# A change to a kernel

A Trainium2 kernel in Tile. Each change is traced through the code before it is run; then its result is given, and at the end why.

## The inputs

From the reference program:

~~~python
D_MODEL = 1024
BATCH = 1
SEQ = 256
DEPTH = 2
HEAD_DIM = 64
ATT_HEADS = D_MODEL // 128
ATT_WIDTH = ATT_HEADS * HEAD_DIM
DILATED_CONFIGS = ((128, 1), (512, 4), (2048, 16))
BLOCK = 128
ROPE_THETA = 10000.0
RWKV_HEAD = 64
RWKV_HEADS = D_MODEL // 128
RWKV_WIDTH = RWKV_HEADS * RWKV_HEAD
DECAY_LORA = 64
AAA_LORA = 64
GATE_LORA = 128
RWKV_COLS = 3 * RWKV_WIDTH + DECAY_LORA + AAA_LORA + GATE_LORA
GMLP_CHUNK = 128
GMLP_GROUPS = 8
GMLP_WIDTH = D_MODEL // 2
GMLP_GROUP_DIM = GMLP_WIDTH // GMLP_GROUPS
N_BRANCH = 3
IN_COLS = 3 * ATT_WIDTH + RWKV_COLS + 2 * GMLP_WIDTH + N_BRANCH * D_MODEL
D_FF = 2816
CONV_WIDTH = 3
RMS_EPS = 1e-6
LN_EPS = 1e-5
GN_EPS = 64e-5
N_HEADS = 8
KV_HEADS = 2
GROUP = N_HEADS // KV_HEADS
Q_DIM = N_HEADS * HEAD_DIM
KV_DIM = KV_HEADS * HEAD_DIM
WINDOW = 128
NUM_BUCKETS = 32
MAX_DISTANCE = 128
CONV_DIM = 512
CONV_WIDTH_2 = 31
N_BRANCHES = 2
GATE_DIM = N_BRANCHES * D_MODEL
PLE_DIM = 256
NEG_INF = -1e9
def setup_inputs(seed=0):
    out = dict(first_inputs(seed))
    for name, value in second_inputs(seed + 1).items():
        if name != "x":
            out[name + "_2"] = value
    return out
def setup_inputs(seed=0):
    import zlib
    import numpy as np
    out = dict(_drawn_inputs(seed))
    spreads = {}
    factors = {'norm_mix': 3.244,
     'rwkv_w_up': 8.0,
     'rwkv_a0': 8.0,
     'rwkv_k_k': 6.893,
     'rwkv_k_a': 5.451,
     'rwkv_gn_w': 8.0,
     'rwkv_gn_b': 8.0,
     'gmlp_ln_g': 8.0,
     'gmlp_ln_b': 8.0,
     'gmlp_b_s': 6.561,
     'ffn_conv_b': 8.0,
     'rel_bias_2': 8.0,
     'norm_ffn1_2': 5.476,
     'norm_mix_2': 6.201,
     'q_norm_2': 8.0,
     'k_norm_2': 8.0,
     'sink_2': 8.0,
     'conv_b_2': 12.279,
     'conv_ln_g_2': 20.535,
     'conv_ln_b_2': 20.197,
     'norm_ffn2_2': 6.141,
     'norm_pe_2': 64.0}
    for name, (base, spread) in spreads.items():
        noise = np.random.default_rng([zlib.crc32(name.encode()), seed]).standard_normal(out[name].shape)
        drawn = base * np.exp(spread * noise) if base else spread * noise
        out[name] = __import__('jax').numpy.asarray(drawn.astype(out[name].dtype))
    for name, factor in factors.items():
        out[name] = (out[name] * factor).astype(out[name].dtype)
    return out
~~~

## The kernel

This version passes the check below. Parts that the changes do not touch are left out, as marked.

~~~python
from contextlib import ExitStack
import math
import numpy as np
import concourse.bass as bass
import concourse.tile as tile
from concourse import mybir
F32 = mybir.dt.float32
F32R = mybir.dt.float32r
AF = mybir.ActivationFunctionType
ALU = mybir.AluOpType
AX = mybir.AxisListType
PSUM = bass.MemoryType.PSUM
DRAM = bass.MemoryType.DRAM
MUL, ADD, SUB, MAX = ALU.mult, ALU.add, ALU.subtract, ALU.max
S = 256
D = 1024
NF = 22
DEPTH = 2
NT = 511
C1 = -0.5 * math.exp(-0.5)
ADA_EVERY = 0.67
ADA_BUFS = 2
PTAPS = 7
ADA_PE = 2
FILL = {("f", 0): ((0, 0), (0, 1)), ("f", 1): ((1, 0), (1, 1))}
PBANKS = (4, 2, 2)
PACE = (0.8, 1.5)
VA = {}
VB = {}
def _cols(table, spec):
    at = 0
    for name, n in spec:
        table[name] = at
        at += n
    return at
NVA = _cols(VA, [("norm_mix", 8), ("norm_ffn", 8), ("mu", 14), ("w0", 4), ("a0", 4), ("k_k", 4), ("k_a", 4),
                 ("r_k", 4), ("gn_w", 4), ("gn_b", 4), ("cw0", 22), ("cw1", 22), ("cw2", 22), ("cb", 22), ("ada", 48), ("ln_g", 4), ("ln_b", 4)])
NVB = _cols(VB, [("norm_ffn1", 8), ("norm_mix", 8), ("norm_ffn2", 8), ("norm_pe", 8), ("qn", 4), ("kn", 1),
                 ("cw", 124), ("cb", 4), ("lg", 4), ("lb", 4)])
CA = {}
NCA = _cols(CA, [("ident", 128), ("blk", 128), ("blk2", 2), ("smask", 128), ("lev", 384), ("eye", 64), ("scan", 256),
                 ("cos", 256), ("sin", 256), ("lnc", 384), ("causal", 128)])
class K:
    def __init__(self, tc, ctx, ins):
        self.tc, self.nc, self.ins = tc, tc.nc, ins
        E = ctx.enter_context
        self.const = E(tc.tile_pool(name="const", bufs=1))
        self.xp = E(tc.tile_pool(name="xp", bufs=1))
        self.hp = E(tc.tile_pool(name="hp", bufs=17))
        self.wk = E(tc.tile_pool(name="wk", bufs=5))
        self.pm = E(tc.tile_pool(name="pm", bufs=PBANKS[0], space=PSUM))
        self.pa = E(tc.tile_pool(name="pa", bufs=PBANKS[1], space=PSUM))
        self.pr = E(tc.tile_pool(name="pr", bufs=PBANKS[2], space=PSUM))
        self.dr = E(tc.tile_pool(name="dr", bufs=1, space=DRAM))
# ... lines 55 to 63 left out
        self.ones = self.const.tile([128, 128], F32, name="ones")
        nc.vector.memset(self.ones, 1.0 / D)
        self.cols = {}
        self.ca = self.const.tile([128, NCA], F32, name="ca")
    def load_ident(self):
        self.nc.scalar.dma_start(self.ca[:, :128], self.ins["ca"][:, :128])
    def load_consts(self):
        m = CA["cos"]
        self.nc.sync.dma_start(self.ca[:, 128:m], self.ins["ca"][:, 128:m])
        self.nc.sync.dma_start(self.ca[:, m:], self.ins["ca"][:, m:])
    def c(self, name, n):
        return self.ca[:, CA[name]:CA[name] + n]
    def k(self, value):
        if value not in self.cols:
            t = self.const.tile([128, 1], F32, name=f"k{len(self.cols)}")
            self.nc.vector.memset(t, value)
            self.cols[value] = t
        return self.cols[value]
    def nm(self, p="t"):
        self.n += 1
        return f"{p}{self.n}"
    def load_x(self):
        t = self.xp.tile([128, 8, S], F32, name="x")
        for i, e in enumerate((self.nc.sync, self.nc.scalar)):
            self.tc.keep_in_program_order(e.dma_start(t[:, 4 * i:4 * i + 4, :], self.ins["x"][:, 4 * i:4 * i + 4, :]))
        return [t[:, k, :] for k in range(8)]
    def tmp(self, n=512):
        if n <= S:
            return self.wk.tile([128, S], F32, tag="t1", name=self.nm("t"), bufs=8)[:, :n]
        return self.wk.tile([128, 512], F32, tag="t2", name=self.nm("t"), bufs=4)[:, :n]
    def h1(self):
        return self.hp.tile([128, S], F32, tag="h", name=self.nm("h"))
    def ps(self):
        return self.pm.tile([128, 512], F32, tag="mm", name=self.nm("ps"))
    def rec(self):
        return self.pr.tile([128, 512], F32, tag="rec", name=self.nm("rec"))
    def aux(self):
        return self.pa.tile([128, 512], F32, tag="aux", name=self.nm("aux"))
    def ring(self, kind):
        pools = [(p, n) for p, nr, ns in self.wps for n in [nr if kind == "raw" else ns] if n]
        order = [(p, n) for r in range(max(n for _, n in pools)) for p, n in pools if r < n]
        i = self.turn[kind]
        self.turn[kind] += 1
        return order[i % len(order)]
    def wload(self, src, n):
        nc = self.nc
        step = 1024 if n % 1024 == 0 else 768
        parts = []
        for a in range(0, n, step):
            m = min(n - a, step)
            p, b = self.ring("raw")
            raw = p.tile([128, 1024], F32, tag="raw", bufs=b, name=self.nm("raw"))
            nc.sync.dma_start(raw[:, :m], src[:, a:a + m])
            p, b = self.ring("split")
            hi = p.tile([128, 1024], F32R, tag="hi", bufs=b, name=self.nm("hi"))
            lo = p.tile([128, 1024], F32R, tag="lo", bufs=b, name=self.nm("lo"))
# ... lines 120 to 123 left out
        def get(c, w=128):
            i, o = c // step, c % step
            return parts[i][0][:, o:o + w], parts[i][1][:, o:o + w]
        return get
    def run(self, products):
        for i, (out, a, b, kw) in enumerate(products):
            ins = self.nc.tensor.matmul(out, a, b, **kw)
            if i:
                self.tc.keep_in_program_order(ins)
    def tick(self, step=ADA_EVERY):
        self.due += step
        while self.due >= 1:
            self.due -= 1
            if self.bg:
                self.bg.pop(0)[1]()
    def need(self, key):
        while self.bg and self.bg[0][0] <= key:
            self.bg.pop(0)[1]()
        self.ada_flush()
    def ada_flush(self, keep=0):
        while len(self.ada_pend) > keep:
            self.ada_pend.pop(0)()
    def weights(self, pool, raw, split):
        self.wps.append((pool, raw, split))
    def mm3(self, ps, w, x, first, last):
        mm = self.nc.tensor.matmul
        mm(ps, w[0], x[0], start=first, stop=False)
        mm(ps, w[0], x[1], start=False, stop=False)
        mm(ps, w[1], x[0], start=False, stop=last)
    def fpair(self, w, x, kt, cols, ps=None):
        ps = self.ps() if ps is None else ps
        for i, c in enumerate(cols):
            for k in range(kt):
                self.mm3(ps[:, i * S:(i + 1) * S], w(c + k * 128), x[k], k == 0, k == kt - 1)
        return ps
    def fmulti(self, ws, x, kt, cols):
        ps = [[self.ps()[:, :S], self.aux()[:, :S]] for _ in ws]
        for k in range(kt):
            for w, p in zip(ws, ps):
                for i, c in enumerate(cols):
                    self.mm3(p[i], w(c + k * 128), x[k], k == 0, k == kt - 1)
        return ps
    def tpair(self, w, x, tt):
        ps = self.ps()
        mm = self.nc.tensor.matmul
        sl = slice(tt * 128, tt * 128 + 128)
        for k in range(8):
            h, l = w(k * 256, 256)
            mm(ps[:, :256], x[k][0][:, sl], h, start=k == 0, stop=False)
            mm(ps[:, :256], x[k][1][:, sl], h, start=False, stop=False)
            mm(ps[:, :256], x[k][0][:, sl], l, start=False, stop=k == 7)
        return ps
    def split(self, src, scale=None, pool=None, tag="h", **kw):
        nc = self.nc
        pool = pool or self.hp
        h = pool.tile([128, S], F32R, tag=tag, name=self.nm("h"), **kw)
        l = pool.tile([128, S], F32R, tag=tag, name=self.nm("l"), **kw)
        if scale is None:
            nc.scalar.copy(h, src)
            nc.vector.tensor_tensor(l, src, h, SUB)
        else:
            nc.scalar.activation(h, src, AF.Copy, scale=scale)
            nc.vector.scalar_tensor_tensor(l, src, scale, h, MUL, SUB)
        return h, l
    def mean_sq(self, x, scale=None, tail=False):
        nc = self.nc
        acc, last = None, None
        for k in range(8):
            sq = self.tmp(S)
            if scale is None:
                nc.scalar.square(sq, x[k])
            else:
                nc.scalar.activation(sq, x[k], AF.Square, scale=scale[:, k:k + 1])
            if k == 7 and tail:
                last = sq
                break
            if acc is not None:
                nc.vector.tensor_tensor(sq, acc, sq, ADD)
            acc = sq
        ps = self.aux()
        parts = [acc] if last is None else [acc, last]
        for t in range(2):
            for i, a in enumerate(parts):
                nc.tensor.matmul(ps[:, t:t + 1], a[:, t * 128:t * 128 + 128], self.ones[:, 0:1], start=i == 0, stop=i == len(parts) - 1)
        return ps[:, :2]
    def rms(self, x, spread=True, tail=False, both=False):
        r = self.inv_rms(self.mean_sq(x, None, tail))
        b = self.spread(r, spread)
        return (r, b) if both else b
    def inv_rms(self, ms):
        nc = self.nc
        r = self.wk.tile([128, 4], F32, tag="st", name=self.nm("rc"), bufs=4)[:, :2]
        nc.scalar.activation(r, ms, AF.Sqrt, bias=self.k(1e-6))
        nc.vector.reciprocal(r, r)
        return r
    def spread(self, r, copy=True):
        nc = self.nc
        ps = self.aux()
        for t in range(2):
            nc.tensor.matmul(ps[:, t * 128:t * 128 + 128], r[:, t:t + 1].to_broadcast([128, 128]), self.c("ident", 128), start=True, stop=True)
        if not copy:
            return ps[:, :S]
        o = self.wk.tile([128, S], F32, tag="rstd", name=self.nm("r"), bufs=2)
        nc.scalar.copy(o, ps[:, :S])
        return o
    def headsum(self, sq, n, ps=None):
        nc = self.nc
        ps = self.aux() if ps is None else ps
        for i in range(n):
            for t in range(2):
                o = (i * 2 + t) * 2
                nc.tensor.matmul(ps[:, o:o + 2], sq[:, i * S + t * 128:i * S + t * 128 + 128], self.c("blk2", 2), start=True, stop=True)
        return ps[:, :n * 4]
    def headback(self, r, i, ps):
        nc = self.nc
        for t in range(2):
            o = (i * 2 + t) * 2
            nc.tensor.matmul(ps[:, t * 128:t * 128 + 128], r[:, o * 64:o * 64 + 128], self.c("ident", 128), start=True, stop=True)
    def headrstd(self, sq, n, scale, eps, ps=None):
        nc = self.nc
        ps = self.headsum(sq, n, ps)
        m = n * 4
        v = self.wk.tile([128, 20], F32, tag="hr", name=self.nm("hv"), bufs=8)[:, :m]
        nc.vector.tensor_scalar(v, ps, scale, eps, MUL, ADD)
        r = self.wk.tile([128, 20], F32, tag="hr", name=self.nm("hr"), bufs=8)[:, :m]
        nc.scalar.sqrt(r, v)
        nc.vector.reciprocal(r, r)
        u = self.wk.tile([128, 20], F32, tag="hr", name=self.nm("hu"), bufs=8)[:, :m]
# ... lines 252 to 257 left out
class Order:
    def __init__(self, pace):
        self.pace = pace
        self.now = 0.0
        self.live = []
        self.done = set()
    def add(self, name, gen, delay=0.5):
        self.live.append([self.now + delay, len(self.live), name, gen])
    def _step(self, e):
        try:
            e[0] = max(e[0], self.now - 2.0) + self.pace * next(e[3])
        except StopIteration:
            self.live.remove(e)
            self.done.add(e[2])
    def advance(self, dt):
        self.now += dt
        while self.live:
            e = min(self.live, key=lambda q: q[0])
            if e[0] > self.now:
                break
            self._step(e)
    def finish(self, *names):
        while not all(n in self.done for n in names):
            e = min(self.live, key=lambda q: q[0])
            self.now = max(self.now, e[0])
            self._step(e)
def v3(t, a):
    return t.rearrange("p (a b) -> p a b", a=a)
def ada_task(G, l, f, mods, cact, pool):
    def run():
        nc = G.nc
        G.ada_flush(ADA_BUFS - 1)
        raw = pool.tile([128, D], F32, tag="adar", bufs=ADA_BUFS, name=G.nm("ada"))
        G.tc.keep_in_program_order(nc.sync.dma_start(raw, G.ins["w_ada"][l, f // 2, :, (f % 2) * D:(f % 2) * D + D]))
        def product():
            G.tc.keep_in_program_order(
                nc.vector.scalar_tensor_tensor(raw, raw, 1.0, cact, MUL, MUL, accum_out=mods[f // 8][:, f % 8:f % 8 + 1]))
        G.ada_pend.append(product)
    return run
class LayerA:
    def __init__(self, G, l, pool, cact, first=None, late=None, ccol=None):
        nc = G.nc
        self.G, self.l = G, l
        self.pool = p = pool
        self.vec = p.tile([128, NVA], F32, tag="vec", name=G.nm("vec"))
        (nc.sync if first is None else nc.scalar).dma_start(self.vec, G.ins["va"][l])
        self.mods = [p.tile([128, 8], F32, tag=f"mod{i}", name=G.nm("mod")) for i in range(6)]
        self.lora = p.tile([128, 2, 512], F32, tag="lora", name=G.nm("lora"), bufs=1)
        nc.gpsimd.memset(self.lora, 0.0)
        self.gup = p.tile([128, 512], F32, tag="gup", name=G.nm("gup"), bufs=1)
        if first is None:
            self.load_small()
        else:
            for k in range(8):
                for f in (8 + k, k):
                    raw = first.tile([128, D], F32, tag="ada", bufs=15, name=G.nm("raw"))
# ... lines 314 to 325 left out
    def load_small(self):
        G = self.G
        for i in range(2):
            G.nc.sync.dma_start(self.lora[64 * i:64 * i + 64, i, :], G.ins["lora"][self.l][64 * i:64 * i + 64, :])
        G.nc.sync.dma_start(self.gup, G.ins["g_up"][self.l])
    def col(self, name, i=0):
        return self.vec[:, VA[name] + i:VA[name] + i + 1]
    def cols(self, name, n):
        return self.vec[:, VA[name]:VA[name] + n]
def mod_cols(G, L, i, norm):
    nc = G.nc
    G.need((L.l, 24 * i + 15))
    sh = L.pool.tile([128, 8], F32, tag=f"sh{i}", name=G.nm("sh"))
    a = L.pool.tile([128, 8], F32, tag=f"am{i}", name=G.nm("am"))
    at = VA["ada"] + 24 * i
    for k in range(0, 8, 2):
        c = slice(k, k + 2)
        nc.vector.tensor_tensor(sh[:, c], L.mods[3 * i][:, c], L.vec[:, at + k:at + k + 2], ADD)
        nc.vector.tensor_tensor(a[:, c], L.mods[3 * i + 1][:, c], L.vec[:, at + 8 + k:at + 10 + k], ADD)
        nc.vector.scalar_tensor_tensor(a[:, c], a[:, c], 1.0, L.vec[:, VA[norm] + k:VA[norm] + k + 2], ADD, MUL)
    return a, sh
def gate_cols(G, L, i, factor):
    nc = G.nc
    G.need((L.l, 24 * i + 23))
    g = L.pool.tile([128, 8], F32, tag=f"gt{i}", name=G.nm("gt"))
    nc.vector.tensor_tensor(g, L.mods[3 * i + 2], L.vec[:, VA["ada"] + 24 * i + 16:VA["ada"] + 24 * i + 24], ADD)
    if factor != 1.0:
        nc.vector.tensor_scalar(g, g, factor, None, MUL)
    return g
def modulated(G, x, a, sh):
    nc = G.nc
    r, first = G.first_rms, G.first_rms is not None
    G.first_rms = None
# ... lines 359 to 361 left out
    for k in range(8):
# ... lines 363 to 367 left out
        else:
            nc.vector.scalar_tensor_tensor(t, x[k], a[:, k:k + 1], r, MUL, MUL)
            h, l = (G.hp.tile([128, S], F32R, tag="h", name=G.nm("h")) for _ in range(2))
# ... lines 371 to 374 left out
def halves(ps):
    return ps if isinstance(ps, list) else [ps[:, :S], ps[:, S:]]
def shifted(G, L, ps, ids, mp, tag, bufs):
    nc = G.nc
    z = mp.tile([128, 2, S], F32, tag=tag, name=G.nm("z"), bufs=bufs)
    for i, f in enumerate(ids):
        p = halves(ps)[i]
        nc.scalar.activation(z[:, i, :], p, AF.Copy, scale=L.omm[:, f:f + 1])
        nc.vector.scalar_tensor_tensor(z[:, i, 1:], p[:, :S - 1], L.col("mu", f), z[:, i, 1:], MUL, ADD)
    return z
BUFS = dict(P=1, iP=1, kkn=1, kp=1, BK=1, AR=2, bv=2, uv=8, SA=1, SR=2, BT=2, AT=1, Q=3, R=1, X=1, Y=1, ST=2, y=1)
def rwkv_pair(G, L, mp, p, zk, zr, zv, zwa, sg, out, O):
# ... lines 387 to 389 left out
    mm = nc.tensor.matmul
    act = nc.scalar.activation
    tt = nc.vector.tensor_tensor
    ts = nc.vector.tensor_scalar
    stt = nc.vector.scalar_tensor_tensor
    ident = G.c("ident", 128)
    def big(tag, shape):
        return mp.tile([128] + shape, F32, tag=tag, name=G.nm(tag), bufs=BUFS[tag])
    def ch(t):
        return t.rearrange("p (c j) -> p c j", j=64)
    def ch2(t):
        return t.rearrange("p (c t j) -> p c t j", t=2, j=64)
    th = G.tmp(S)
    ps = G.rec()
# ... lines 404 to 415 left out
    act(iP, th, AF.Exp, scale=-1.0)
# ... lines 417 to 423 left out
    rin = G.wk.tile([128, 20], F32, tag="hr", name=G.nm("rin"), bufs=8)[:, :4]
# ... lines 425 to 430 left out
    ps = G.rec()
# ... lines 432 to 436 left out
    act(kp, ag, AF.Identity, scale=L.kah[:, p:p + 1], bias=L.okah[:, p:p + 1])
# ... lines 438 to 441 left out
    BK = big("BK", [2, 4, 64])
# ... lines 443 to 445 left out
    AR = big("AR", [4, 2, 64])
# ... lines 447 to 451 left out
    Pe = G.wk.tile([128, 4], F32, tag="Pe", name=G.nm("Pe"), bufs=2)
# ... lines 453 to 456 left out
    ps = G.rec()
    rkb = mp.tile([128, 128], F32, tag="rkb", name=G.nm("rkb"), bufs=1)
# ... lines 459 to 464 left out
    UV = [big("uv", [128]) for _ in range(4)]
    ps = G.rec()
# ... lines 467 to 472 left out
    def stack(c):
        return BK[:, c // 2, 2 * (c % 2):2 * (c % 2) + 2, :]
    SA, SR = big("SA", [2, 4, 64]), big("SR", [2, 4, 64])
# ... lines 476 to 484 left out
    BT = big("BT", [4, 128])
    ps = G.rec()
# ... lines 487 to 490 left out
    WV = L.wz[p % 2]
    ps = G.rec()
# ... lines 493 to 500 left out
    AT = big("AT", [4, 64])
    at = AT.rearrange("p (t h) j -> p h t j", t=2)
    nc.vector.tensor_copy(at[64:128], SA[64:128, :, 0::2, :])
    nc.vector.tensor_copy(at[0:64], SA[0:64, :, 1::2, :])
    def lev(m):
        return G.ca[:, CA["lev"] + 64 * m:CA["lev"] + 64 * m + 64].unsqueeze(1).to_broadcast([128, 4, 64])
    yield 0.6
    Q = big("Q", [4, 64])
    tt(Q, AT, lev(0), MUL)
    tt(Q, Q, G.c("eye", 64).unsqueeze(1).to_broadcast([128, 4, 64]), ADD)
    for m in range(1, 6):
        yield 0.7
        R = big("R", [4, 64])
        nc.vector.transpose(R.rearrange("p a b -> p (a b)"), Q.rearrange("p a b -> p (a b)"))
        X = big("X", [4, 64])
        tt(X, AT, lev(m), MUL)
        yield 0.6
        ps = G.rec()
# ... lines 519 to 522 left out
        Y = big("Y", [S])
        nc.scalar.copy(Y, ps[:, :S])
        yield 0.5
        ps = G.rec()
# ... lines 527 to 532 left out
        Q = nQ
# ... lines 534 to 537 left out
    ST = None
    for c in range(4):
        bu = 64 if c % 2 == 0 else 0
        U = UV[c]
# ... lines 542 to 573 left out
        if c < 3:
            ST = nST
    ps = G.rec()
# ... lines 577 to 584 left out
    ps = G.rec()
# ... lines 586 to 589 left out
    ps = G.rec()
    mm(ps[:, :S], L.gup[:, p * 128:p * 128 + 128], sg, start=True, stop=True)
    yield 0.8
    o = mp.tile([128, S], F32, tag="yr", name=G.nm("yr"), bufs=4)
    stt(o, y, L.col("gn_b", p), ps[:, :S], ADD, MUL)
    out[p] = o
def rope(G, mp, ps):
    nc = G.nc
    tt = nc.vector.tensor_tensor
    rot = G.tmp()
    for q, s in ((0, 32), (32, 0), (64, 96), (96, 64)):
        nc.scalar.copy(rot[q:q + 32, :], ps[s:s + 32, :])
    qk = mp.tile([128, 512], F32, tag="qk", name=G.nm("qk"), bufs=2)
    tt(v3(qk, 2), v3(ps, 2), G.c("cos", S).unsqueeze(1).to_broadcast([128, 2, S]), MUL)
    tt(v3(rot, 2), v3(rot, 2), G.c("sin", S).unsqueeze(1).to_broadcast([128, 2, S]), MUL)
    tt(qk, qk, rot, ADD)
    return qk
def attention_a(G, mp, qk, V, pair, out, O):
# ... lines 608 to 610 left out
    mm = nc.tensor.matmul
    ident = G.c("ident", 128)
# ... lines 613 to 618 left out
    for sp in sps:
        sc = G.tmp(384)
        nc.vector.scalar_tensor_tensor(sc, sp[:, :384], 0.125, G.c("lnc", 384), MUL, ADD)
        st = G.wk.tile([128, 4], F32, tag="st", name=G.nm("st"), bufs=4)
# ... lines 623 to 648 left out
def mix_a(G, L, x, l, mp, pre, dbg=None):
    nc = G.nc
    mm = nc.tensor.matmul
    tt = nc.vector.tensor_tensor
    stt = nc.vector.scalar_tensor_tensor
# ... lines 654 to 658 left out
    L.omm = L.pool.tile([128, 14], F32, tag="omm", name=G.nm("omm"))
    nc.vector.tensor_scalar(L.omm, L.cols("mu", 14), -1.0, 1.0, MUL, ADD)
    L.half = L.pool.tile([128, 16], F32, tag="halfc", name=G.nm("halfc"))
    L.w0h, L.a0h, L.kah, L.okah = (L.half[:, 4 * i:4 * i + 4] for i in range(4))
# ... lines 663 to 666 left out
    L.lnb = L.pool.tile([128, 4], F32, tag="lnb", name=G.nm("lnb"))
    nc.vector.tensor_scalar(L.lnb, L.cols("ln_b", 4), float(D), None, MUL)
    def pair(i):
        return G.fpair(G.wload(w_in[l, i], 2048), h, 8, (0, 1024))
    L.wz = [mp.tile([128, 4, 128], F32, tag=f"wz{i}", name=G.nm("wz")) for i in range(2)]
    for t in L.wz:
        nc.gpsimd.memset(t, 0.0)
    O = Order(PACE[0])
# ... lines 675 to 680 left out
    act(sg, zgg, AF.Tanh, scale=0.5)
    nc.vector.tensor_scalar(sg, sg, 0.5, 0.5, MUL, ADD)
    yr, ya, yg = [None] * 4, [None] * 4, [None] * 4
    zkr, zv = {}, {}
    V = [mp.tile([128, 512], F32, tag="V", name=G.nm("V"), bufs=2) for _ in range(2)]
    gv = []
    gu = []
    def z_kr(p):
        zkr[p] = shifted(G, L, pair(6 + p) if p else first[1], (4 + p, p), mp, "zkr", 3)
        O.advance(cost)
    def z_v(j):
        z = shifted(G, L, first[2] if j == 0 and len(first) > 2 else pair(10 + j), (8 + 2 * j, 9 + 2 * j), mp, "zv", 1)
        zv[2 * j], zv[2 * j + 1] = z[:, 0, :], z[:, 1, :]
        O.advance(cost)
    def start(p):
        O.add(f"r{p}", rwkv_pair(G, L, mp, p, zkr[p][:, 0, :], zkr[p][:, 1, :], zv[p], zwa, sg, yr, O), 1.0)
    def values(i):
        w = G.wload(w_in[l, 4 + i], 2048)
        for t in range(2):
            ps = G.tpair(w, h, t)
            nc.scalar.copy(V[t][:, i * 256:i * 256 + 256], ps[:, :256])
            O.advance(cost / 2)
    def heads(i):
        qk = rope(G, mp, pair(i))
        O.add(f"a{i}", attention_a(G, mp, qk, V, i, ya, O), 2.5)
        O.advance(cost)
    def gmlp_v():
        gv.extend(mp.tile([128, 512], F32, tag="V", name=G.nm("gv"), bufs=2) for _ in range(2))
        for i in range(2):
            w = G.wload(w_in[l, 15 + i], 2048)
            for t in range(2):
                ps = G.tpair(w, h, t)
                act(gv[t][:, i * 256:i * 256 + 256], ps[:, :256], AF.Gelu_apprx_tanh)
                O.advance(cost / 2)
    def gmlp_u(i):
        u = mp.tile([128, 2, S], F32, tag="qk", name=G.nm("gu"), bufs=2)
        act(u, v3(pair(13 + i), 2), AF.Gelu_apprx_tanh)
        gu.append(u)
        O.advance(cost)
    def gmlp_bias():
        for w in wst:
            tt(w, w, G.c("causal", 128).unsqueeze(1).to_broadcast([128, 4, 128]), MUL)
        yield 1.5
        for p in range(4):
            ps = G.aux()
            G.run([(ps[64 * g:64 * g + 64, :128], G.ones[:, :64], wst[p // 2][:, 2 * (p % 2) + g, :], dict(start=True, stop=True)) for g in range(2)])
            yield 0.7
            stt(bsp[:, p, :], ps[:, :128], L.lnb[:, p:p + 1], bsp[:, p, :], MUL, ADD)
    def gmlp_norm(t):
        st = G.wk.tile([128, 6], F32, tag="bn", name=G.nm("bn"), bufs=2)
        nc.vector.bn_stats(st, gv[t])
        ag = G.wk.tile([128, 4], F32, tag="ag", name=G.nm("ag"), bufs=2)
        nc.vector.bn_aggr(ag[:, 0:2], st)
        yield 1.0
        act(ag[:, 2:3], ag[:, 1:2], AF.Sqrt, bias=G.k(1e-5))
        yield 0.5
        nc.vector.reciprocal(ag[:, 2:3], ag[:, 2:3])
        nc.vector.tensor_scalar(gv[t], gv[t], ag[:, 0:1], ag[:, 2:3], SUB, MUL)
    def gmlp_out():
        for p in range(4):
            ps = G.aux()
            for t in range(2):
                for g in range(2):
                    mm(ps[64 * g:64 * g + 64, t * 128:t * 128 + 128], gv[t][:, (2 * p + g) * 64:(2 * p + g) * 64 + 64],
                       wst[p // 2][:, 2 * (p % 2) + g, :], start=True, stop=True)
            yield 0.8
            s = G.tmp(S)
            stt(v3(s, 2), v3(ps[:, :S], 2), L.col("ln_g", p), bsp[:, p, :].unsqueeze(1).to_broadcast([128, 2, 128]), MUL, ADD)
            tt(s, s, gu[p // 2][:, p % 2, :], MUL)
            yg[p] = G.split(s, pool=mp, tag="ys", bufs=9)
    merged = [None] * 4
    def gates(n):
        out = []
        for dp in range(4):
            g = mp.tile([128, 512], F32, tag="gate", name=G.nm("gate"), bufs=4)
            act(g, pair(17 + 4 * n + dp), AF.Tanh, scale=0.5)
            out.append(g)
            O.advance(cost)
        return out
    def branch(n, y, gate):
        for dp in range(4):
            if dp % 2 == 0:
                w = G.wload(G.ins["w_branch"][l, n, dp // 2], 2048)
            ps = G.fpair(w, y, 4, ((dp % 2) * 1024, (dp % 2) * 1024 + 512))
            if merged[dp] is None:
                merged[dp] = mp.tile([128, 512], F32, tag="mg", name=G.nm("mg"), bufs=4)
                stt(merged[dp], gate[dp], 1.0, ps, ADD, MUL)
            else:
                stt(gate[dp], gate[dp], 1.0, ps, ADD, MUL)
                tt(merged[dp], merged[dp], gate[dp], ADD)
            O.advance(cost / 2)
# ... lines 772 to 781 left out
    bsp = mp.tile([128, 4, 128], F32, tag="bsp", name=G.nm("bsp"), bufs=1)
# ... lines 783 to 787 left out
    wst = [mp.tile([128, 2, S], F32, tag="zkr", name=G.nm("ws"), bufs=3).rearrange("p a (b j) -> p (a b) j", b=2) for _ in range(2)]
# ... lines 789 to 805 left out
    O.finish("go")
    branch(2, yg, gate)
    gate = gates(1)
    O.finish("r0", "r1", "r2", "r3")
# ... lines 810 to 816 left out
    for dp in range(4):
        w = G.wload(G.ins["w_out"][l, dp], 2048)
        for i in range(2):
            ps = G.ps()
            G.fpair(w, ms, 8, (1024 * i,), ps)
            o = x[2 * dp + i]
            stt(o, ps[:, :S], gt[:, 2 * dp + i:2 * dp + i + 1], x[2 * dp + i], MUL, ADD)
            out.append(o)
    if dbg:
        dbg(locals())
    return out
def down(G, s, w_out, x, evac):
    out = []
    for d in range(8):
        ps = G.ps()
        for c in range(2):
            w = G.wload(w_out[d, c], 11 * 128)
            for k in range(11):
                G.mm3(ps[:, :S], w(k * 128), s[c * 11 + k], c + k == 0, c == 1 and k == 10)
        o = x[d]
        evac(d, o, ps[:, :S])
        out.append(o)
    return out
def ffn_a(G, L, x, l, mp, hook):
    nc = G.nc
    stt = nc.vector.scalar_tensor_tensor
    am, sh = mod_cols(G, L, 1, "norm_ffn")
    h = modulated(G, x, am, sh)
# ... lines 845 to 847 left out
    for f in range(NF):
        if f == 8:
            hook()
        ps = first[f] if f < 2 else G.fpair(G.wload(G.ins["ffn_up"][l, f], 2048), h, 8, (0, 1024))
        a, g = halves(ps)
        t = G.tmp(S)
        nc.scalar.activation(t, a, AF.Identity, scale=L.col("cw2", f), bias=L.col("cb", f))
        stt(t[:, 1:], a[:, :S - 1], L.col("cw1", f), t[:, 1:], MUL, ADD)
        stt(t[:, 2:], a[:, :S - 2], L.col("cw0", f), t[:, 2:], MUL, ADD)
        nc.scalar.activation(t, t, AF.Gelu_apprx_tanh)
        nc.vector.tensor_tensor(t, t, g, MUL)
        s.append(G.split(t, pool=mp, tag="s", bufs=46))
    gt = gate_cols(G, L, 1, 1.0)
    return down(G, s, G.ins["ffn_down"][l], x, lambda d, o, ps: stt(o, ps, gt[:, d:d + 1], x[d], MUL, ADD))
class LayerB:
    def __init__(self, G, l, pool):
        nc = G.nc
        self.vec = pool.tile([128, NVB], F32, tag="vecb", name=G.nm("vec"))
        nc.sync.dma_start(self.vec, G.ins["vb"][l])
        self.sink = pool.tile([128, 8], F32, tag="sink", name=G.nm("sink"))
        nc.sync.dma_start(self.sink, G.ins["sink"][l].to_broadcast([128, 8]))
    def col(self, name, i=0):
        return self.vec[:, VB[name] + i:VB[name] + i + 1]
def norm_b(G, L, x, norm):
    xs = [G.split(x[k], L.col(norm, k)) for k in range(8)]
    return xs, G.rms(x)
def ffn_b(G, xs, r, x, w_in, w_out, mp):
# ... lines 875 to 878 left out
        ps = G.fpair(G.wload(w_in[f], 2048), xs, 8, (0, 1024))
# ... lines 880 to 884 left out
        s.append(G.split(sg, pool=mp, tag="s", bufs=46))
    return down(G, s, w_out, x, lambda d, o, ps: nc.vector.scalar_tensor_tensor(o, ps, 0.5, x[d], MUL, ADD))
def bias_rows(G, pool):
    nc = G.nc
    oh = pool.tile([128, 512], F32, tag="pj", name="onehot", bufs=5)[:33, :]
    nc.sync.dma_start(oh, G.ins["onehot"])
    rel = pool.tile([33, 8], F32, tag="rel", name="rel")
    nc.vector.memset(rel, -1e9)
    nc.sync.dma_start(rel[0:32, :], G.ins["rel_bias"])
    sk = G.dr.tile([128, 512], F32, name="skew")
    ps = G.aux()
    rel16 = pool.tile([33, 128], F32, tag="rel16", name="rel16")
    nc.vector.tensor_copy(v3(rel16, 16), rel.unsqueeze(1).to_broadcast([33, 16, 8]))
    nc.tensor.matmul(ps, rel16, oh, start=True, stop=True)
    t = pool.tile([128, 512], F32, tag="pj", name="ohb", bufs=5)
# ... lines 900 to 902 left out
def bias_table(G, pool, sk):
    bias = pool.tile([128, 8, 2, 256], F32, tag="bias", name="bias")
    for q in range(2):
        for a in range(0, 128, 16):
            src = bass.AP(tensor=sk.tensor, offset=sk.offset + 127 - a + (128 if q == 0 else 0), ap=[[8 * 512 - 1, 16], [512, 8], [1, 256]])
            G.nc.gpsimd.dma_start(bias[a:a + 16, :, q, :], src)
    return bias
def attention_b(G, mp, qn, kn, V, bias, sink, j, out, O):
    while j >= 2 and f"t{j - 2}" not in O.done:
        yield 0.5
    nc = G.nc
    mm = nc.tensor.matmul
    tt = nc.vector.tensor_tensor
    act = nc.scalar.activation
    ident = G.c("ident", 128)
    scs, pts = [], []
    sps = [G.aux() for _ in range(2)]
# ... lines 920 to 922 left out
    for kv in range(2):
        h = 4 * kv + j
        sp = sps[kv]
        sc = mp.tile([128, 512], F32, tag="sc", name=G.nm("sc"), bufs=4)
        nc.vector.scalar_tensor_tensor(sc, sp, 0.125, bias[:, h, :, :].rearrange("p a b -> p (a b)"), MUL, ADD)
        st = G.wk.tile([128, 8], F32, tag="stb", name=G.nm("st"), bufs=4)
        nc.vector.tensor_reduce(st[:, 0:2], v3(sc, 2), AX.X, MAX)
        nc.vector.tensor_scalar(st[:, 0:2], st[:, 0:2], sink[:, h:h + 1], -1.0, MAX, MUL)
        for q in range(2):
            act(sc[:, q * S:(q + 1) * S], sc[:, q * S:(q + 1) * S], AF.Exp, bias=st[:, q:q + 1], accum_out=st[:, 2 + q:3 + q])
        act(st[:, 4:6], st[:, 0:2], AF.Exp, bias=sink[:, h:h + 1])
        scs.append((sc, st))
    yield 2.5
    for sc, st in scs:
        tt(st[:, 2:4], st[:, 2:4], st[:, 4:6], ADD)
        nc.vector.reciprocal(st[:, 2:4], st[:, 2:4])
        for q in range(2):
            act(sc[:, q * S:(q + 1) * S], sc[:, q * S:(q + 1) * S], AF.Copy, scale=st[:, 2 + q:3 + q])
    yield 1.5
    for sc, st in scs:
        tp = G.aux()
        for q in range(2):
            for t in range(2):
                nc.tensor.transpose(tp[:, t * S + q * 128:t * S + q * 128 + 128], sc[:, q * S + t * 128:q * S + t * 128 + 128], ident)
        yield 0.5
        pt = mp.tile([128, 512], F32, tag="pt", name=G.nm("pt"), bufs=2)
# ... lines 949 to 957 left out
def mix_b(G, L, x, l, mp, bias, dbg=None):
    nc = G.nc
    mm = nc.tensor.matmul
    tt = nc.vector.tensor_tensor
    stt = nc.vector.scalar_tensor_tensor
    act = nc.scalar.activation
    ident = G.c("ident", 128)
    O = Order(PACE[1])
    cost = 5.2
    xs = [G.split(x[k], L.col("norm_mix", k)) for k in range(8)]
    rc, r = G.rms(x, both=True)
    rb = r.unsqueeze(1).to_broadcast([128, 2, S])
    cwh = L.pool.tile([128, 124], F32, tag="cwh", name=G.nm("cwh"))
    nc.vector.tensor_scalar(cwh, L.vec[:, VB["cw"]:VB["cw"] + 124], 0.5, None, MUL)
    lh = L.pool.tile([128, 8], F32, tag="lh", name=G.nm("lh"))
    nc.vector.tensor_scalar(lh, L.vec[:, VB["lg"]:VB["lg"] + 8], 0.5, None, MUL)
    def pair(i):
        return G.fpair(G.wload(G.ins["w_in_2"][l, i], 2048), xs, 8, (0, 1024))
    r4 = mp.tile([128, 8], F32, tag="r4", name=G.nm("r4"))
    nc.vector.tensor_copy(v3(r4[:, 0:4], 2), rc.unsqueeze(2).to_broadcast([128, 2, 2]))
    tt(r4[:, 4:8], r4[:, 0:4], r4[:, 0:4], MUL)
    def headnorm(sq, n):
        ps = G.headsum(sq, n)
        yield 0.8
        m = n * 4
        v, w, u = (G.wk.tile([128, 20], F32, tag="hr", name=G.nm("hv"), bufs=8)[:, :m] for _ in range(3))
# ... lines 984 to 996 left out
    V = []
    ya = [None] * 4
    def heads():
        for t in range(2):
            ps = G.aux()
            nc.tensor.transpose(ps[:, :128], qs[2][:, 1, t * 128:t * 128 + 128], ident)
            v = mp.tile([128, 128], F32, tag="Vb", name=G.nm("V"), bufs=2)
            act(v, ps[:, :128], AF.Copy, scale=rc[:, t:t + 1])
            V.append(v)
        for i in (2, 0, 1):
            n = 2 if i < 2 else 1
            sq = G.tmp(n * S)
            nc.scalar.square(sq, qs[i][:, :n, :].rearrange("p a b -> p (a b)"))
# ... lines 1010 to 1013 left out
            for m in range(n):
                G.headback(w, m, ps[:, m * S:(m + 1) * S])
            yield 0.8
            for m in range(n):
                stt(qs[i][:, m, :], qs[i][:, m, :], L.col("qn", 2 * i + m) if i < 2 else L.col("kn"), ps[:, m * S:(m + 1) * S], MUL, MUL)
            if i < 2:
                for j in (2 * i, 2 * i + 1):
                    O.add(f"h{j}", attention_b(G, mp, qs[j // 2][:, j % 2, :], qs[2][:, 0, :], V, bias, L.sink, j, ya, O), 0.6 + 4.0 * (j % 2))
    for i in (2, 0, 1):
        q = mp.tile([128, 2, S], F32, tag="q", name=G.nm("q"), bufs=3)
        nc.scalar.copy(q.rearrange("p a b -> p (a b)"), pair(i))
        qs.append(q)
        O.advance(cost)
    qs = qs[1:] + qs[:1]
    O.add("q", heads(), 0.5)
    cy = [None] * 4
    pmu = []
    def conv(i, t):
        act(t[:, S:], t[:, S:], AF.Tanh, scale=0.5)
        cp = mp.tile([128, S + 30], F32, tag="cp", name=G.nm("cp"), bufs=3)
        nc.vector.memset(cp[:, 0:15], 0.0)
        nc.vector.memset(cp[:, S + 15:], 0.0)
        yield 0.5
        stt(cp[:, 15:S + 15], t[:, S:], 1.0, t[:, :S], ADD, MUL)
        dg = []
        yield 1.0
        ps = G.rec()
        for jj in range(PTAPS):
            d = mp.tile([128, 128], F32, tag="dg", name=G.nm("dg"), bufs=4)
            act(d, ident, AF.Copy, scale=cwh[:, jj * 4 + i:jj * 4 + i + 1])
            mm(ps[:, :S], d, cp[:, jj:jj + S], start=jj == 0, stop=jj == PTAPS - 1)
        yield 0.5 * PTAPS
        y = mp.tile([128, S], F32, tag="cy", name=G.nm("cy"), bufs=4)
        act(y, ps[:, :S], AF.Identity, bias=L.col("cb", i))
        for jj in range(PTAPS, 31):
            stt(y, cp[:, jj:jj + S], cwh[:, jj * 4 + i:jj * 4 + i + 1], y, MUL, ADD)
            yield 0.6
        cy[i] = y
    for i in range(4):
        t = mp.tile([128, 512], F32, tag="cvg", name=G.nm("t"), bufs=1)
        tt(v3(t, 2), v3(pair(3 + i), 2), rb, MUL)
        O.add(f"c{i}", conv(i, t), 0.6)
        O.advance(cost)
    gates = []
    for dp in range(8):
        g = mp.tile([128, 512], F32, tag="gateb", name=G.nm("gate"), bufs=8)
        tt(v3(g, 2), v3(pair(7 + dp), 2), rb, MUL)
        act(g, g, AF.Tanh, scale=0.5)
        gates.append(g)
        O.advance(cost)
    yc = [None] * 4
    def norm():
        ps = G.rec()
        for i in range(4):
            mm(ps[:, :S], G.ones, cy[i], start=i == 0, stop=i == 3)
        yield 0.6
        for i in range(4):
            stt(cy[i], ps[:, :S], -2.0, cy[i], MUL, ADD)
        ps = G.rec()
        for i in range(4):
            sq = G.tmp(S)
            nc.scalar.square(sq, cy[i])
            mm(ps[:, :S], G.ones, sq, start=i == 0, stop=i == 3)
        yield 2.0
        rs = mp.tile([128, S], F32, tag="crs", name=G.nm("crs"), bufs=1)
        act(rs, ps[:, :S], AF.Sqrt, scale=2.0, bias=G.k(1e-5))
        yield 0.5
        nc.vector.reciprocal(rs, rs)
        for i in range(4):
            stt(cy[i], cy[i], lh[:, i:i + 1], rs, MUL, MUL)
            th = G.tmp(S)
            act(th, cy[i], AF.Tanh, bias=lh[:, 4 + i:5 + i])
            act(cy[i], cy[i], AF.Identity, bias=lh[:, 4 + i:5 + i])
            yield 0.6
            stt(cy[i], th, 1.0, cy[i], ADD, MUL)
            yc[i] = G.split(cy[i], pool=mp, tag="ysb", bufs=16)
    O.finish("h0", "h1", "h2", "h3", "c0", "c1", "c2", "c3")
    O.add("n", norm())
    for dp in range(4):
        if dp % 2 == 0:
            w = G.wload(G.ins["w_mix"][l, 0, dp // 2], 2048)
        m = gates[dp]
        stt(m, m, 1.0, G.fpair(w, ya, 4, ((dp % 2) * 1024, (dp % 2) * 1024 + 512)), ADD, MUL)
        O.advance(cost / 2)
    O.finish("n")
    for dp in range(4):
        if dp % 2 == 0:
            w = G.wload(G.ins["w_mix"][l, 1, dp // 2], 2048)
        g = gates[4 + dp]
        stt(g, g, 1.0, G.fpair(w, yc, 4, ((dp % 2) * 1024, (dp % 2) * 1024 + 512)), ADD, MUL)
        tt(g, g, gates[dp], ADD)
    ms = [G.split(gates[4 + d // 2][:, (d % 2) * S:(d % 2) * S + S]) for d in range(8)]
    out = []
    for dp in range(4):
        w = G.wload(G.ins["w_o"][l, dp], 2048)
        for i in range(2):
            ps = G.ps()
            G.fpair(w, ms, 8, (1024 * i,), ps)
            o = x[2 * dp + i]
            stt(o, ps[:, :S], 0.5, x[2 * dp + i], MUL, ADD)
            out.append(o)
    if dbg:
        dbg(locals())
    return out
def project(G, mp, parts, tag="pj"):
    nc = G.nc
    def tile(dt=F32):
        return mp.tile([128, 512], dt, tag=tag, name=G.nm("pj"), bufs=5 if tag == "pj" else 4)
    for l in sorted({l for l, _ in parts}):
        hs = [h for q, h in parts if q == l]
        if l not in G.pj:
            G.pj[l] = G.dr.tile([4, 128, 512], F32, name=f"proj{l}")
        pt, hi, lo = tile(), tile(F32R), tile(F32R)
# ... lines 1127 to 1137 left out
def pe_b(G, L, x, l, pj, last):
    nc = G.nc
    tt = nc.vector.tensor_tensor
    stt = nc.vector.scalar_tensor_tensor
    xs = [G.split(x[k], L.col("norm_pe", k)) for k in range(8)]
    r = G.rms(x)
    rb = r.unsqueeze(1).to_broadcast([128, 2, S])
    out = []
    for dp in range(4):
        w = G.wload(G.ins["w_gate"][l, dp], 2048)
        for n in ((0, 1),) if not (last and dp == 3) else ((0,), (1,)):
            m = len(n) * S
            ps = G.fpair(w, xs, 8, [1024 * i for i in n])
            g = G.tmp()[:, :m]
            tt(v3(g, len(n)), v3(ps[:, :m], len(n)), rb[:, :len(n)], MUL)
            nc.scalar.activation(g, g, AF.Tanh, scale=0.5)
            stt(g, g, 1.0, pj[dp][:, n[0] * S:n[0] * S + m], ADD, MUL)
            for i in n:
                o = x[2 * dp + i]
                stt(o, g[:, (i - n[0]) * S:(i - n[0] + 1) * S], 0.5, x[2 * dp + i], MUL, ADD)
                if last:
                    nc.sync.dma_start(G.outs["out"][:, 2 * dp + i, :], o)
                out.append(o)
    return out
def build(tc, ins, outs, stages="AB", depth=DEPTH, dbg=None):
    with ExitStack() as ctx:
        G = K(tc, ctx, ins)
        G.outs = outs
        nc = G.nc
        G.weights(ctx.enter_context(tc.tile_pool(name="wpa", bufs=1)), 3, 4)
        x = []
        LB = nf = sk = pre = None
        def load_x():
            x.extend(G.load_x())
        if "A" in stages:
            with tc.tile_pool(name="la", bufs=2) as lp, tc.tile_pool(name="lc", bufs=1) as lc:
                cact = lc.tile([128, D], F32, name="cact")
                pre = []
                def load_w(i):
                    pre.append(G.wload(ins["w_in"][0, i], 2048))
                with tc.tile_pool(name="st", bufs=1) as sp:
                    G.weights(sp, 3, 2)
                    ccol = sp.tile([128, 8], F32, name="ccol")
# ... lines 1181 to 1187 left out
                    def late(k):
                        if k in (1, 2):
                            load_w({1: 12, 2: 6}[k])
                    L = [LayerA(G, 0, lp, cact, sp, late, ccol)]
                    G.wps.pop()
                L[0].load_small()
                G.load_consts()
                for l in range(depth):
                    with tc.tile_pool(name=f"ma{l}", bufs=1) as mp:
                        x = mix_a(G, L[l], x, l, mp, pre, dbg)
                        pre = None
                    with tc.tile_pool(name=f"fa{l}", bufs=1) as mp, tc.tile_pool(name=f"wxa{l}", bufs=1) as wx:
# ... lines 1200 to 1202 left out
                        def hook():
                            nonlocal sk, LB, nf
                            if l > 0:
                                return
                            sk = bias_rows(G, mp)
                            LB = LayerB(G, 0, G.const)
                            nf = G.const.tile([128, 16], F32, name="nf")
                            nc.sync.dma_start(nf[:, :8], ins["norm_final"])
                            nc.vector.tensor_tensor(nf[:, 8:], nf[:, :8], LB.vec[:, VB["norm_ffn1"]:VB["norm_ffn1"] + 8], MUL)
                        x = ffn_a(G, L[l], x, l, mp, hook)
                        G.wps.pop()
        else:
            G.load_ident()
            load_x()
            G.load_consts()
            with tc.tile_pool(name="la", bufs=1) as lp:
                sk = bias_rows(G, lp)
            LB = LayerB(G, 0, G.const)
# ... lines 1221 to 1226 left out
        lp = ctx.enter_context(tc.tile_pool(name="lb", bufs=1))
        G.weights(ctx.enter_context(tc.tile_pool(name="wpb", bufs=1)), 3, 2)
        for l in range(depth):
            if l:
                LB = LayerB(G, l, lp)
            LB.pool = lp
            with tc.tile_pool(name=f"fb1{l}", bufs=1) as mp:
                if l == 0 and "A" in stages:
# ... lines 1235 to 1237 left out
                    t = G.wk.tile([128, 4], F32, tag="st", name=G.nm("rc"), bufs=4)
# ... lines 1239 to 1244 left out
                    for k in range(8):
                        nc.vector.scalar_tensor_tensor(x[k], x[k], nf[:, k:k + 1], b1, MUL, MUL)
                else:
                    xs, r = norm_b(G, LB, x, "norm_ffn1")
                if l == 0:
                    bias = bias_table(G, lp, sk)
                x = ffn_b(G, xs, r, x, ins["ffn1_in"][l], ins["ffn1_out"][l], mp)
            with tc.tile_pool(name=f"mb{l}", bufs=1) as mp:
                x = mix_b(G, LB, x, l, mp, bias, dbg)
            with tc.tile_pool(name=f"pe{l}", bufs=1) as pp:
                with tc.tile_pool(name=f"fb2{l}", bufs=1) as mp:
# ... lines 1256 to 1258 left out
                    pj = [pp.tile([128, 512], F32, tag="pj", name=G.nm("pj"), bufs=4) for _ in range(4)]
# ... lines 1260 to 1263 left out
def _feat(v):
    v = np.asarray(v)
    return np.swapaxes(v.reshape(v.shape[:-1] + (-1, 128)), -1, -2)
def _tok(x):
    return np.ascontiguousarray(x.T.reshape(-1, 128, x.shape[0]).transpose(1, 0, 2))
def _tiles(w):
    L, k, f = w.shape
    return w.reshape(L, k // 128, 128, f // 128, 128).transpose(0, 3, 2, 1, 4)
def _pairs(t):
    L, n, _, kt, _ = t.shape
    return np.ascontiguousarray(t.reshape(L, n // 2, 2, 128, kt, 128).transpose(0, 1, 3, 2, 4, 5)).reshape(L, n // 2, 128, -1)
def _down(w):
    L = w.shape[0]
    return np.ascontiguousarray(w.reshape(L, 2, 11, 128, 8, 128).transpose(0, 4, 1, 3, 2, 5)).reshape(L, 8, 2, 128, 1408)
def _up(w):
    t = _tiles(w)
    t = np.stack([t[:, :NF], t[:, NF:]], axis=2)
    return np.ascontiguousarray(t.transpose(0, 1, 3, 2, 4, 5)).reshape(w.shape[0], NF, 128, 2048)
def _consts():
    c = np.zeros((128, NCA), np.float32)
    def put(name, v):
        c[:, CA[name]:CA[name] + v.shape[1]] = v
    p = np.arange(128)
    put("ident", np.eye(128))
    put("blk", (p[:, None] // 64 == p[None, :] // 64) / 64.0)
    put("blk2", (p[:, None] // 64 == np.arange(2)[None, :]) * 1.0)
# ... lines 1290 to 1308 left out
def _onehot():
    rel = np.arange(NT) - 255
    n = np.abs(rel)
    nf = np.maximum(n, 1).astype(np.float32)
    large = 8 + (np.log(nf / np.float32(8)) / np.float32(math.log(16)) * np.float32(8)).astype(np.int32)
    large = np.minimum(large, 15)
    b = np.where(rel > 0, 16, 0) + np.where(n < 8, n, large)
    b = np.where(n <= 128, b, 32)
    oh = np.zeros((33, 512), np.float32)
    oh[b, np.arange(NT)] = 1.0
    oh[32, 511] = 1.0
    return oh
def arrays(**i):
    i = {k: np.asarray(v) for k, v in i.items()}
    L = DEPTH
# ... lines 1324 to 1336 left out
    def tm(a):
        return i["w_in"][:, :, a:a + 256].reshape(L, 8, 128, 256).transpose(0, 2, 1, 3).reshape(L, 128, 2048)
# ... lines 1339 to 1373 left out
def kernel(**inputs):
    import concourse.bacc as bacc
    from concourse.bass_utils import run_bass_kernel_spmd
    nc = bacc.Bacc("TRN2", target_bir_lowering=False, num_devices=1)
    host = {f"in_{k}": np.ascontiguousarray(v) for k, v in arrays(**inputs).items()}
    ins = {k[3:]: nc.dram_tensor(k, v.shape, mybir.dt.from_np(v.dtype), kind="ExternalInput").ap() for k, v in host.items()}
    out = nc.dram_tensor("out_0", (128, 8, S), F32, kind="ExternalOutput").ap()
    with tile.TileContext(nc) as tc:
        build(tc, ins, {"out": out})
    r = run_bass_kernel_spmd(nc, [host], core_ids=[0])
    got = r.results[0]["out_0"]
    return np.ascontiguousarray(got.transpose(1, 0, 2).reshape(D, S).T).reshape(1, S, D)
~~~

## The check

Each version is built for the chip and then run in the instruction-level simulator with its race detector on. The run must end, and the outputs must be finite and agree with the reference within bounds. A version can fail by a data race, a semaphore race, a deadlock, NaN or inf, wrong values, a read of memory that it has not written, or a refusal by the build. The simulator fills memory that was never written with NaN and refuses most reads of bytes that still belong to an earlier tile. Tile gives a tile its slot at its first write; tiles of one tag take their slots in the order in which the code first writes them, while other ready work may be reordered; a deadlock over slots is found when the kernel is built.

## Change 1, to the kernel above

~~~diff
--- before.py
+++ after.py
@@ -20,7 +20,7 @@
 C1 = -0.5 * math.exp(-0.5)
 ADA_EVERY = 0.67
 ADA_BUFS = 2
-PTAPS = 7
+GTAPS = 8
 ADA_PE = 2
 FILL = {("f", 0): ((0, 0), (0, 1)), ("f", 1): ((1, 0), (1, 1))}
 PBANKS = (4, 2, 2)
@@ -1035,19 +1035,28 @@
         nc.vector.memset(cp[:, S + 15:], 0.0)
         yield 0.5
         stt(cp[:, 15:S + 15], t[:, S:], 1.0, t[:, :S], ADD, MUL)
-        dg = []
+        def wt(jj):
+            return cwh[:, jj * 4 + i:jj * 4 + i + 1]
+        def other(jj):
+            if jj == 31 - GTAPS:
+                act(yg, cp[:, jj:jj + S], AF.Copy, scale=wt(jj))
+            else:
+                u = mp.tile([128, S], F32, tag="cyt", name=G.nm("cyt"), bufs=2)
+                act(u, cp[:, jj:jj + S], AF.Copy, scale=wt(jj))
+                nc.gpsimd.tensor_tensor(yg, yg, u, ADD)
         yield 1.0
-        ps = G.rec()
-        for jj in range(PTAPS):
-            d = mp.tile([128, 128], F32, tag="dg", name=G.nm("dg"), bufs=4)
-            act(d, ident, AF.Copy, scale=cwh[:, jj * 4 + i:jj * 4 + i + 1])
-            mm(ps[:, :S], d, cp[:, jj:jj + S], start=jj == 0, stop=jj == PTAPS - 1)
-        yield 0.5 * PTAPS
+        while i >= 2 and cy[i - 2] is None:
+            yield 0.5
         y = mp.tile([128, S], F32, tag="cy", name=G.nm("cy"), bufs=4)
-        act(y, ps[:, :S], AF.Identity, bias=L.col("cb", i))
-        for jj in range(PTAPS, 31):
-            stt(y, cp[:, jj:jj + S], cwh[:, jj * 4 + i:jj * 4 + i + 1], y, MUL, ADD)
+        acc, yg = G.rec()[:, :S], y
+        act(acc, cp[:, 0:S], AF.Identity, scale=wt(0), bias=L.col("cb", i))
+        rest = list(range(31 - GTAPS, 31))
+        for jj in range(1, 31 - GTAPS):
+            if rest and jj % 2:
+                other(rest.pop(0))
+            stt(acc, cp[:, jj:jj + S], wt(jj), acc, MUL, ADD)
             yield 0.6
+        tt(y, acc, yg, ADD)
         cy[i] = y
     for i in range(4):
         t = mp.tile([128, 512], F32, tag="cvg", name=G.nm("t"), bufs=1)
~~~

### Trace

1. The diff in order.
   - Hunk 1: `PTAPS = 7` becomes `GTAPS = 8`.
   - Hunk 2a: inside `conv`, helpers `wt(jj)` and `other(jj)` appear. `other` writes `yg` (SBUF, tag `cy`) and a new tag `cyt` ([128,256] F32, 2 slots), using ScalarE and GpSimd.
   - Hunk 2b: the `dg` tiles (4 slots of [128,128]) and the PE matmuls of taps 0..6 go away.
   - Hunk 2c: a polling loop on `cy[i - 2]` is added. `acc` is now a `rec` PSUM tile, seeded by ScalarE and then updated in place by VectorE for taps 1..22. A final `tt(y, acc, yg, ADD)` joins the halves.

2. Names. Does anything still read `PTAPS`? The printed readers were the two loops and `yield 0.5 * PTAPS`, all removed. `yg` is assigned by `acc, yg = G.rec()[:, :S], y` in `conv`, and `other` closes over it. Every call to `other` comes after that line, so the variable is bound. `tt`, `stt` and `act` are locals of `mix_b`. `ident` keeps its other readers. The names close.

3. Tap coverage. `rest = list(range(23, 31))` is 8 taps, 23..30. Tap 0 is the seed, and `range(1, 23)` gives 1..22. Total is 1 + 22 + 8 = 31.
   - Trip jj=1: odd, pops 23, and 23 == 31 - 8, so ScalarE writes `yg` as a fresh Copy.
   - Trip jj=3: pops 24, writes `u`, and GpSimd adds.
   - Trip jj=15: pops 30, and `rest` is empty.
   - Trips 16..22: only `stt`.
   
   The slice for tap 30 is `cp[:, 30:286]`, and `cp` has S + 30 = 286 columns. It is inside the tile. The weight column is `jj * 4 + i`, at most 123 of 124.

4. Who writes the bytes first? `cp` columns 0..14 and 271..285 come from the memsets, and 15..270 from `stt`. That covers 0..285. `acc[:, :256]` is written whole by the Identity activation before the first `stt` reads it. `yg` is written whole at tap 23 before the first GpSimd add. The other 256 columns of the `rec` tile are never read. No unwritten read appears.

5. Operand rules. Seed: SBUF in, fp32 PSUM out on ScalarE, with scale and bias as [128,1] columns; the kernel's `act(kp, ...)` has the same column form, and the Trainium skill's ScalarE page lists pointer scale and bias. `stt(acc, cp, wt, acc, ...)` has one PSUM tensor input and one SBUF input, and writes fp32. The Trainium skill's PSUM page allows at most one PSUM tensor input on VectorE, so this is within the limit. The final `tt` has `acc` in PSUM and `yg` in SBUF, again one. `nc.gpsimd.tensor_tensor(yg, yg, u, ADD)` has only SBUF operands, so GpSimd's lack of a PSUM port is not touched.

6. Values. `tt(y, acc, yg, ADD)` writes the address it reads through `yg`, with the same pattern, so elementwise order is harmless. The seed is `cp[0:S] * w0 + cb`. Previously the bias was added to the PE sum of taps 0..6. The sum is the same, reordered in fp32. No matmul accumulates onto `acc`, so the written-bits do not matter to it. Later matmuls into these banks in the printed `norm` start with `start=i == 0`.

7. Can two engines meet on the `acc` bank or on `yg`? The bank has one ScalarE write, then VectorE only. The `stt` at jj=1 depends on the seed through the tile, and Tile orders that. On `yg` the chain is ScalarE write, seven GpSimd adds, then the VectorE read. Each is a tracked dependency on one tile. For `cyt`, `u` of tap 26 reuses the slot of tap 24 only after the GpSimd add that read it, which is the tile's release. Each Q7 core adds in its own partitions as well. Two live `acc` tiles have different banks, since a PSUM tile is padded to one bank.

8. `rec` slots: 2. Can more than two convs hold one? conv 2 stays in `while i >= 2 and cy[i - 2] is None` until conv 0 has emitted its final `tt`, and conv 3 likewise for conv 1. So at most two accumulations are open in emission order. Whether `attention_b` or `heads` take `rec` tiles lies in omitted lines. Suppose one does, between trips of conv 0 and 1: it waits for an `acc` to be released. The remaining work of conv 0 needs its own `cp`, `cwh`, `y` and a `cyt` slot, none of which depends on attention. It is ready work and completes, freeing the bank. Even an attention holding one `rec` tile while wanting another meets convs that finish on their own. No cycle forms from the printed lines.

9. `cyt` order as a second slot chain. Before conv 0 ends, only conv 0 and conv 1 write `cyt`. Each `u` reads its own `cp` and its reader is the GpSimd add right behind it in code. That add needs only `yg` of the same conv. Slots turn over with no hold across a yield.

10. `cp` has 3 slots, and conv 3's memsets want conv 0's slot. Starts are 5.2 apart, so conv 3 begins near 16 after conv 0 is added. Conv 0 needs about 0.6 + 0.75 + 1.5 + 22 * 0.9 = 22.7. The memsets of `cp` 3 are therefore emitted while conv 0 still has taps left. Do those taps wait on conv 3? They need `cp` 0, `acc` 0, `cyt` and `y` 0. The `cyt` tiles coded before conv 0's end belong to convs 0 and 1 only, so none of them waits for `cp` 3. The memsets wait and the ready taps pass them. `cvg` with 1 slot: conv i reads `t` in its first two steps, both before the new polling loop, so the next `t` is not held by it.

11. Does the polling end? Each poll yields 0.5, so `e[0]` grows by at least 0.75 and the `min` over `self.live` in `advance` and `finish` picks the smaller time of conv 0 next. `O.finish(... "c0".."c3")` steps the earliest entry until all are done. Conv 0 and 1 have no poll, so `cy[0]` and `cy[1]` are set. `norm` is added only after that, so it reads four set entries.

12. Space: `dg` gave back 4 * 512 = 2048 bytes per partition, and `cyt` takes 2 * 1024 = 2048. There is no growth. `cy` stays at 4 slots for 4 tiles, and the PSUM pools are unchanged.

13. Weighing. No fault is reached. The riskiest new access is the long-held `acc` in a two-slot `rec` pool. It is closed by `while i >= 2 and cy[i - 2] is None` and by the fact that an open conv depends on nothing queued behind it. The remaining doubt is the omitted users of `rec`. The forecast is that the version will pass.

Verdict before the run: it passes the check (chance of passing: 84 in 100).

### Result

The version passed the check. It also gave the right result on a Trainium2 chip.

## Why change 1 passed

A near version deadlocked:

~~~text
DeadlockException: Deadlock detected!
Tile cwh4158_23685 (needed by I-23686, InstTensorScalarPtr from kernel.py::971) is waiting for a slot of tag 'cwh' of pool 'lb' (bufs=1); all of that tag's slots are held by cwh2977_16496.
Tile lh4159_23687 (needed by I-23688, InstTensorScalarPtr from kernel.py::973) is waiting for a slot of tag 'lh' of pool 'lb' (bufs=1); all of that tag's slots are held by lh2978_16498.
Tile cp3060_17023 (needed by I-17024, InstMemset from kernel.py::1034) is waiting for a slot of tag 'cp' of pool 'mb0' (bufs=3); all of that tag's slots are held by cp3017_16766, cp3029_16842, cp3046_16936.
[cut]
~~~

From that version to this one:

~~~diff
--- before.py
+++ after.py
@@ -1046,4 +1046,6 @@
                 nc.gpsimd.tensor_tensor(yg, yg, u, ADD)
         yield 1.0
+        while i >= 2 and cy[i - 2] is None:
+            yield 0.5
         y = mp.tile([128, S], F32, tag="cy", name=G.nm("cy"), bufs=4)
         acc, yg = G.rec()[:, :S], y
~~~

The place most easily broken is slot order of tag `cyt` (`bufs=2`) against tag `cp` (`bufs=3`). The code decides it. `_step` uses `max(e[0], self.now - 2.0)`, so in each 5.2 advance a conv emits only three taps. Count advances from the one after conv 0 is added: conv 0 emits jj 1-3 in the second, 10-12 in the fifth, 13-15 in the sixth.

Without the added loop, conv 3 emits its first `cyt` (jj=3) in the fifth. Conv 0's uses at jj=13 and 15 come later in code. By the rule that tiles of one tag are first written in code order, they queue behind conv 3's `u`. That `u` reads conv 3's `cp`, which needs a slot from conv 0, 1 or 2. All three still owe `cyt` writes behind it: a cycle.

The near version's message fits: `cp3060_17023` waits, with all slots held by three earlier `cp` tiles, likely those of convs 0 to 2. It is cut before any `cyt` line, so that link is derived, not printed. The `cwh` and `lh` waits belong to the next layer and likely only follow.

`while i >= 2 and cy[i - 2] is None` keeps conv 2 behind conv 0's last tap and conv 3 behind conv 1's. Conv 0 can therefore release its `cp` before any `cyt` needs conv 3's.

The trace in hindsight. Step 10 decided it: no `cyt` tile coded before conv 0's end waits for the fourth `cp`. Step 9 supports it.

Step 10's timing is false: "Conv 0 needs about 0.6 + 0.75 + 1.5 + 22 * 0.9 = 22.7". It drops the `self.now - 2.0` floor. With three taps per advance, conv 0's final `tt` comes in the ninth advance, at 46.8. The old figure would put conv 0's last `cyt` before conv 3's first and so hide the danger the loop removes.

Step 7 is inexact in "`u` of tap 26 reuses the slot of tap 24": conv 0 and conv 1 share the two `cyt` slots and interleave, so that pairing holds only for a conv running alone. The release after the GpSimd add holds either way.

Step 13 is false in "The riskiest new access is the long-held `acc`": the ring ran through `cyt` and `cp`, though the same line closes it. Step 8 rested partly on omitted `rec` users; the build's pass settles that doubt.

To carry over. When interleaved generators keep one tile across yields and repeatedly take slots of another shared tag, work out the real emission order from the scheduler code, clamps included. Then check whether an older generator's remaining first writes queue behind a newer one's that needs the older one's held slot.
